# A change to a kernel

A Trainium2 kernel in raw Bass. Each change is traced through the code before it is run; then its result is given, and at the end why.

## The inputs

From the reference program:

~~~python
D_MODEL = 1024
BATCH = 1
SEQ = 2048
DEPTH = 1
DEC_BATCH = 8
DEC_SEQ = 8
PAST_LEN = 16384
PAGE_SIZE = 128
MIX_WIDTH = D_MODEL
CONV_WIDTH = MIX_WIDTH // 2
CONV_GROUPS = 8
CONV_K = 3
M_WIDTH = MIX_WIDTH - CONV_WIDTH
M_HEADS = 4
HEAD_DIM = M_WIDTH // M_HEADS
N_META = 16
CHUNK = 128
EPS = 1e-6
PROJ_SPLITS = [CONV_WIDTH, CONV_WIDTH, CONV_WIDTH, CONV_WIDTH,
               M_WIDTH, M_WIDTH, M_WIDTH, M_WIDTH, M_WIDTH,
               M_HEADS, M_HEADS]
PROJ_WIDTH = sum(PROJ_SPLITS)
kernel_name = 'hymba_conv_mlstm_decode_step'
_drawn_inputs = setup_inputs
def setup_inputs(seed: int = 0) -> dict:
    key = jax.random.key(seed)
    ks = jax.random.split(key, 16)
    f32 = jnp.float32
    return {
        'x_prompt': jax.random.normal(ks[0], (BATCH, SEQ, D_MODEL), f32),
        'x_sample': jax.random.normal(ks[1], (DEC_BATCH, DEC_SEQ, D_MODEL), f32),
        'state_conv': jax.random.normal(ks[2], (DEC_BATCH, CONV_K - 1, CONV_WIDTH), f32),
        'state_mlstm_c': 0.5 * jax.random.normal(ks[3], (DEC_BATCH, M_HEADS, HEAD_DIM, HEAD_DIM), f32),
        'state_mlstm_n': 0.5 * jax.random.normal(ks[4], (DEC_BATCH, M_HEADS, HEAD_DIM), f32),
        'state_mlstm_m': jax.random.normal(ks[5], (DEC_BATCH, M_HEADS), f32),
        'meta_tokens': jax.random.normal(ks[6], (N_META, D_MODEL), f32),
        'norm_gain': 1.0 + 0.05 * jax.random.normal(ks[7], (D_MODEL,), f32),
        'w_in': jax.random.normal(ks[8], (D_MODEL, PROJ_WIDTH), f32) * D_MODEL ** -0.5,
        'conv_w': jax.random.normal(ks[9], (CONV_K, CONV_WIDTH), f32) * CONV_K ** -0.5,
        'b_igate': 0.1 * jax.random.normal(ks[10], (M_HEADS,), f32),
        'b_fgate': jnp.linspace(3.0, 6.0, M_HEADS, dtype=f32) + 0.1 * jax.random.normal(ks[11], (M_HEADS,), f32),
        'mh_norm_gain': 1.0 + 0.05 * jax.random.normal(ks[12], (M_WIDTH,), f32),
        'w_out': jax.random.normal(ks[13], (MIX_WIDTH, D_MODEL), f32) * MIX_WIDTH ** -0.5,
        'final_norm_gain': 1.0 + 0.05 * jax.random.normal(ks[14], (D_MODEL,), f32),
    }
def setup_inputs(seed=0):
    import zlib
    import numpy as np
    out = dict(_drawn_inputs(seed))
    spreads = {}
    factors = {'meta_tokens': 2.695, 'mh_norm_gain': 5.424}
    for name, (base, spread) in spreads.items():
        noise = np.random.default_rng([zlib.crc32(name.encode()), seed]).standard_normal(out[name].shape)
        drawn = base * np.exp(spread * noise) if base else spread * noise
        out[name] = __import__('jax').numpy.asarray(drawn.astype(out[name].dtype))
    for name, factor in factors.items():
        out[name] = (out[name] * factor).astype(out[name].dtype)
    return out
~~~

## The kernel

This version passes the check below. Parts that the changes do not touch are left out, as marked.

~~~python
import concourse.bass as bass
from concourse import mybir
from contextlib import ExitStack
F32 = mybir.dt.float32
F16 = mybir.dt.float16
BF16 = mybir.dt.bfloat16
ALU = mybir.AluOpType
ACT = mybir.ActivationFunctionType
P = 128
D = 1024
KT = D // P
SEQ = 2048
# ... lines 13 to 15 left out
H = 4
CW = 512
NB, CH = 4, 4
BT = CH * P
NTOK = MIX + SEQ
# ... lines 21 to 24 left out
K, V, Q, GC, HC, GB, ZC, O, ZM = range(9)
NT = 9
TILE_COL = {GB: 0, GC: CW, HC: 2 * CW, ZC: 3 * CW, Q: 4 * CW, K: 5 * CW, V: 6 * CW, O: 7 * CW, ZM: 8 * CW}
# ... lines 28 to 41 left out
A11, A12, A22, S1, S2, S3, S4 = range(7)
# ... lines 43 to 48 left out
X_SQUARE = [{Q: 6, GC: 7, HC: 8, ZC: 9, O: 10}, {K: 11, V: 12, GC: 13, HC: 14}, {K: 15, V: 16}]
X_PARTS = [{Q: 5, GC: 6, HC: 7, GB: 8, O: 9, ZM: 10}, {V: 11, Q: 12, HC: 13, GB: 14}, {V: 15, Q: 16}]
# ... lines 51 to 53 left out
SPLIT_AT_HALF = {Q: (3, 4), GC: (5,), HC: (6,), GB: (7,), ZC: (8,)}
# ... lines 55 to 60 left out
def t1_uses(b, first):
    names = []
    for t in range(NT):
        names += {K: ["mix cols"] if b == 0 else [], Q: ["cols"]}.get(t, []) if first else []
        names += {Q: ["args"], GC: ["kv"], HC: ["score"], GB: ["num"], O: ["hT"]}.get(t, []) if b == 0 else []
# ... lines 66 to 84 left out
def nth(g, b):
    return g * NB + b
# ... lines 87 to 93 left out
    def mark(self, instruction, sem, value):
        self.last = (sem, value)
# ... lines 96 to 103 left out
def build(nc, x_prompt, x_sample, state_conv, state_c, state_n, state_m, meta, norm_gain, w_in, conv_w,
# ... lines 105 to 107 left out
    with ctx:
# ... lines 109 to 113 left out
        xTh, xTl = sb("xTh", [P, KT, NTOK], F16), sb("xTl", [P, KT, NTOK], F16)
# ... lines 115 to 154 left out
        dp = sb("dp", [P, BT])
        eh = sb("eh", [P, BT])
        kw = sb("kw", [P, BT])
        u, gcs, yc = sb("u", [P, BT + 2]), sb("gcs", [P, BT]), sb("yc", [P, BT])
        tz, to = sb("tz", [P, BT]), sb("to", [P, BT])
        ysum = sb("ysum", [P, 2, 4, P])
        G, zs = (ysum[:, i, :, :].rearrange("p o t -> p (o t)") for i in range(2))
# ... lines 162 to 165 left out
        ysumst = sb("ysumst", [P, 2, 4, 2, P], F16)
        rows = sb("rows", [P, MIX])
# ... lines 168 to 187 left out
        x_raw = [x[:, :] for x in xs] + [ysum[:, :, :, :].rearrange("p a o t -> p (a o t)"),
                                         ysumst[:, :, :, :, :].rearrange("p r o s t -> p (r o s t)").bitcast(F32), xmore[:, :]]
        early = [x[:, :].bitcast(F16) for x in (kf, qf, dp, eh, kw, yc, tz, to)]
# ... lines 191 to 195 left out
        yops = [[w_pair(Wh, Q), w_pair(Wl, Q), w_pair(Wh, HC), w_pair(Wl, HC)],
                [w_pair(Wh, ZC), w_pair(Wl, ZC), flat[2].bitcast(F16)[:, 0:YOPS * 2 * P], cs16[:, 0:YOPS * 2 * P]]]
        bank = [ctx.enter_context(nc.psum_tensor(f"bank{i}", [P, BT], F32)) for i in range(8)]
        PB, T0, T1, A, S, N = bank[0:2], bank[2], bank[3], bank[4], bank[5], bank[6:8]
# ... lines 200 to 205 left out
        xt_in = [sem(f"xt_in{i}") for i in range(3)]
# ... lines 207 to 211 left out
        x_high, x_low = sem("x_high"), sem("x_low")
# ... lines 213 to 237 left out
        y_sums, y_sums_high, y_sums_low, y_out_s = (
            sem(n) for n in ("y_sums", "y_sums_high", "y_sums_low", "y_out_s"))
# ... lines 240 to 259 left out
        def x_tokens(unit):
            return (0, MIX) if unit == 0 else (MIX + (unit - 1) * P, P)
        def x_high_rows(unit):
            return early[2 * unit] if unit < X_EARLY else x_late[:, (unit % 2) * D:(unit % 2 + 1) * D]
        def x_low_rows(unit):
            return early[2 * unit + 1] if unit < X_EARLY else x_raw[x_buffer(unit)].bitcast(F16)[:, 0:D]
# ... lines 266 to 270 left out
        def x_turned(eng, unit):
            eng.wait_ge(xt_in[unit % 3], 32 * (unit // 3 + 1))
# ... lines 273 to 280 left out
        def y_quarter(ap, m):
            return ap.rearrange("p (r m t) -> p r m t", r=2, m=2)[:, :, m, :]
# ... lines 283 to 301 left out
        def load_rows(queue, done, at, *parts):
            for src in parts:
# ... lines 304 to 307 left out
        def _(sp):
            def load_x(unit):
                i = x_buffer(unit)
                if unit == 0:
                    sp.dma_start(xs[0][0:META, :], meta).then_inc(x_in[0], 16)
                    sp.dma_start(xs[0][META:MIX, :], x_sample.rearrange("b t d -> (b t) d")).then_inc(x_in[0], 16)
                else:
                    if unit >= X_EARLY + 3:
                        x_turned(sp, unit - 3)
                    elif X_EARLY + 2 > unit >= X_EARLY:
                        sp.wait_ge(x_low, unit - X_EARLY + 1)
                    r = (unit - 1) * P
                    sp.dma_start(x_raw[i], x_prompt[0, r:r + P, :]).then_inc(x_in[i], 16)
            def turn_x(unit):
                tok, n = x_tokens(unit)
                if unit >= 3:
                    x_turned(sp, unit - 3)
                sp.wait_ge(x_high, unit + 1)
                sp.dma_start_transpose(xTh[:, :, tok:tok + n], x_high_rows(unit)[0:n, :]).then_inc(xt_in[unit % 3], 16)
                sp.wait_ge(x_low, unit + 1)
                sp.dma_start_transpose(xTl[:, :, tok:tok + n], x_low_rows(unit)[0:n, :]).then_inc(xt_in[unit % 3], 16)
            def next_w(t):
                sp.wait_ge(w_low, t - STAGES + 1)
                load_w(sp, 0, t)
            load_x(0)
            load_x(1)
            load_x(2)
            load_w(sp, 0, 0)
            load_x(3)
            load_x(4)
            for unit in range(X_EARLY):
                turn_x(unit)
            next_w(3)
            load_x(5)
            load_x(6)
            load_states(sp, 0)
            next_w(4)
            next_w(5)
            load_x(7)
            next_w(6)
# ... lines 348 to 355 left out
            for unit in range(XUNITS - 3, XUNITS):
                x_turned(sp, unit)
# ... lines 358 to 382 left out
            def load_operand(op):
                for part, w in enumerate((xTh, xTl)):
# ... lines 385 to 391 left out
            for third, ops in enumerate(((B_T1, B_T4), (B_T2, B_21), (B_T3, B_22))):
# ... lines 393 to 432 left out
        def _(pool):
# ... lines 434 to 446 left out
            def x_power(unit):
                n = MIX if unit == 0 else P
                pool.wait_ge(x_sq, unit + 1)
                pool.tensor_scalar(msx[0:n, unit:unit + 1], ssx[0:n, unit:unit + 1], 1.0 / D, EPS, ALU.mult, ALU.add).then_inc(x_ms, 1)
# ... lines 451 to 483 left out
                                        fill=NEG, base=-at, pattern=[[0, n]], channel_multiplier=1))
            step(pool.memset(segind[:, :], 1.0))
            step(pool.affine_select(out=segind[:, :], in_=segind[:, :], compare_op=ALU.is_ge, fill=0.0, base=-META,
                                    pattern=[[-DS, DB]], channel_multiplier=1))
            pool.affine_select(out=segind[:, :], in_=segind[:, :], compare_op=ALU.is_ge, fill=0.0, base=META + DS - 1,
                               pattern=[[DS, DB]], channel_multiplier=-1).then_inc(const2, 1)
            pool.wait_ge(const2, 1)
            x_power(5)
            for unit in range(6, 9):
                x_power(unit)
            def store_y(g, b, part):
                done, out = ((yc_low, y_out_c), (ym_low, y_out_m))[part]
                pool.wait_ge(done, nth(g, b) + 1)
                ops = y_ops[2 * b:2 * b + 2, bass.ds(g, 1), :, :].rearrange("r g p e -> p (r g) e")
                src = yst[:, part, :, :, :].rearrange("p (r m) s t -> p r (m s t)", r=2)
                if part:
                    pool.dma_start(ops[:, :, A12 * 2 * P:(A22 + 1) * 2 * P], src).then_inc(out, 16)
                else:
                    pool.dma_start(ops[:, :, 0:2 * P], src[:, :, 0:2 * P]).then_inc(out, 16)
            def y_operands(g, b):
                n = nth(g, b)
                for i, (op, x, y) in enumerate(((S1, y_quarter(yc[:, :], 1), y_quarter(dp[:, :], 1)),
                                                (S2, ysum[:, :, 0, :], y_quarter(yc[:, :], 0)),
                                                (S3, y_quarter(yc[:, :], 0), y_quarter(yc[:, :], 1)),
                                                (S4, y_quarter(dp[:, :], 0), ysum[:, :, 1, :]))):
                    pool.tensor_tensor(ysum[:, :, op - S1, :], x, y, ALU.add if op == S1 else ALU.subtract).then_inc(y_sums, 1)
                    pool.wait_ge(y_sums, n * 4 + (i + 1))
            def store_sums(g, b):
                pool.wait_ge(y_sums_high, nth(g, b) + 1)
                parts = ysumst[:, :, :, :, :].rearrange("p r o s t -> p (r o) s t")
                pool.tensor_tensor(parts[:, :, 1, :], ysum[:, :, :, :].rearrange("p r o t -> p (r o) t"), parts[:, :, 0, :],
                                   ALU.subtract).then_inc(y_sums_low, 1)
                pool.wait_ge(y_sums_low, nth(g, b) + 1)
                dst = y_ops[2 * b:2 * b + 2, bass.ds(g, 1), :, S1 * 2 * P:].rearrange("r g p e -> p (r g) e")
                pool.dma_start(dst, ysumst[:, :, :, :, :].rearrange("p r o s t -> p r (o s t)")).then_inc(y_out_s, 16)
            def output_sums(slab):
                pool.wait_ge(wo_in[slab % STAGES], slab_loads(slab))
                pool.wait_ge(wo_low, slab)
                raw, sums = w_raw(slab), wtmp
                b11, b12, b21, b22 = raw[:, 0, 0, :], raw[:, 0, 1, :], raw[:, 1, 0, :], raw[:, 1, 1, :]
                for op, x, y in ((B_T1, b12, b11), (B_T2, b22, sums[:, B_T1, :]), (B_T3, b22, b12), (B_T4, b21, sums[:, B_T2, :])):
                    pool.tensor_tensor(sums[:, op, :], x, y, ALU.subtract).then_inc(wo_sums, 1)
                    pool.wait_ge(wo_sums, 4 * slab + op + 1)
            def store_mixed(g, part):
                done, out = ((mx_yc_low, mx_out_c), (mx_ym_low, mx_out_m))[part]
                pool.wait_ge(done, g + 1)
                dst = y_mid[bass.ds(g + H * part, 1), :, :, 0:MIX].rearrange("k p s t -> p (k s) t")
                pool.dma_start(dst, ystm[:, part, :, :]).then_inc(out, 16)
            def pool_block(g, b, first):
                for unit in ((), (11, 12), (15, 16))[b] if first else ():
                    x_power(unit)
                if not (first and b == 0):
                    store_y(g if b else g - 1, b - 1 if b else NB - 1, 1)
                    y_operands(g if b else g - 1, b - 1 if b else NB - 1)
                for unit in ((), (13,), ())[b] if first else ():
                    x_power(unit)
                if not (first and b == 0):
                    store_sums(g if b else g - 1, b - 1 if b else NB - 1)
                for unit in ((), (14,), ())[b] if first else ():
                    x_power(unit)
                if b == 0:
                    pool.wait_ge(mx_ms, g + 1)
                    pool.tensor_tensor(hm[:, 4:5], hm[:, 3:4], halves[0:MIX, 0:1], ALU.pow).then_inc(mx_rs, 1)
                if first and b == 0:
                    x_power(9)
                if b == 0:
                    store_mixed(g, 0)
                if b == 1:
                    pool.wait_ge(mx_states, g + 1)
                    dst = c_s[:, bass.ds(g, 1), :, :].rearrange("b h d v -> d (b h) v")
                    pool.dma_start(dst, cs[:, :, 0:P]).then_inc(cs_out, 16)
                if (g, b) in SLAB_FIRST:
                    output_sums(SLAB_FIRST[g, b])
                store_y(g, b, 0)
                if (g, b) in SLAB_FIRST:
                    output_sums(SLAB_FIRST[g, b] + 1)
                if first and b == 0:
                    x_power(10)
                pool.wait_ge(h_ms, nth(g, b) + 1)
                pool.tensor_tensor(hrs[:, :], hms[:, :], halves[:, :], ALU.pow).then_inc(h_rs, 1)
                if b == 0:
                    store_mixed(g, 1)
                if b == NB - 1:
                    pool.wait_ge(s_free, nth(g, b) * 3 + 3)
                    pool.dma_start(c_p[0, bass.ds(g, 1), :, :].rearrange("h d v -> d (h v)"), cn[:, 0:P]).then_inc(cn_out, 16)
            for b in range(NB - 1):
                pool_block(0, b, True)
            for g in range(1, H):
                pool_block(g - 1, NB - 1, False)
                for b in range(NB - 1):
                    pool_block(g, b, False)
            pool_block(H - 1, NB - 1, False)
            store_y(H - 1, NB - 1, 1)
            y_operands(H - 1, NB - 1)
            def residuals(n):
                pool.wait_ge(r_in[n % 2], 32 * (n // 2 + 1))
                pool.wait_ge(p1_copied, n + 1)
                z1, z2 = Z[n % 2]
                for part in (z1[:, BT:D], z2[:, BT:D], z2[:, 0:BT]):
                    pool.tensor_tensor(part, part, p1s[n % 2], ALU.add).then_inc(x_plus, 1)
            def b_power(tile, n):
                pool.wait_ge(b_ms, tile + 1)
                pool.tensor_tensor(rsx[0:n, tile:tile + 1], msx[0:n, tile:tile + 1], halves[0:n, 0:1], ALU.pow).then_inc(b_rs, 1)
            def store_unit(n):
                for m in (1, 0):
                    b_power(1 + 2 * n + 1 - m, P)
                for m in (1, 0) if n < UNITS - 1 else ():
                    pool.wait_ge(b_out, 1 + 2 * n + 1 - m + 1)
                    r0 = (2 * n + m) * P
                    pool.dma_start(y_prompt[0, r0:r0 + P, :], Z[n % 2][m]).then_inc(b_store[n % 2], 16)
            residuals(0)
            store_sums(H - 1, NB - 1)
            pool.wait_ge(finals, 1)
# ... lines 597 to 620 left out
        def _(pe):
            mm = nc.tensor.matmul
            def split_product(out, wh, wl, k0, k1, tok, n):
                for k in range(k0, k1):
                    xh, xl = xTh[:, k, tok:tok + n], xTl[:, k, tok:tok + n]
# ... lines 626 to 629 left out
            def value_product(out, tok, n):
                for k in range(KT):
                    xh, xl = xTh[:, k, tok:tok + n], xTl[:, k, tok:tok + n]
# ... lines 633 to 640 left out
            def gates(units, tok, n, count):
                for unit in units:
                    x_turned(pe, unit)
                use_t1(count)
                for k in range(KT):
                    mm(T1[:, 0:n], Wg[:, k, :], xTh[:, k, tok:tok + n], start=(k == 0), stop=False)
                    last = mm(T1[:, 0:n], Wg[:, k, :], xTl[:, k, tok:tok + n], start=False, stop=(k == KT - 1))
# ... lines 648 to 662 left out
            def chunk(g, b, c, first):
                n = nth(g, b)
# ... lines 665 to 676 left out
                mm(out, dp[:, c * P:(c + 1) * P], v1[:, c, :], start=True, stop=False)
# ... lines 678 to 683 left out
            def at_half(g, b, t, first):
                n = nth(g, b)
# ... lines 686 to 701 left out
            def at_end(g, b, t, first):
                n = nth(g, b)
# ... lines 704 to 739 left out
            def mixed_end(g, b, t, first):
# ... lines 741 to 749 left out
                if t == HC:
# ... lines 751 to 766 left out
            def pe_block(g, b, first):
                for t in range(NT):
# ... lines 769 to 785 left out
                    elif first and b == 0 and t == K:
                        for c in range(CH):
# ... lines 788 to 793 left out
                            x_turned(pe, 1 + c)
# ... lines 795 to 818 left out
            for h in range(2):
# ... lines 820 to 822 left out
                for k, i, op in terms:
                    mm(SMP[h][:, :], ysmp[:, k, :], w_operand(xTh, i, op), start=(k == 0 and op == B_11), stop=False)
                    last = mm(SMP[h][:, :], ysmp[:, k, :], w_operand(xTl, i, op), start=False, stop=(k == KT - 1))
# ... lines 826 to 828 left out
            def product(n, bank_, y_op, w_op, start):
                for i in range(H):
                    y = yops[n % 2][i][:, y_op * 2 * P:(y_op + 1) * 2 * P]
                    yh, yl = y[:, 0:P], y[:, P:2 * P]
                    wh, wl = w_operand(xTh, i, w_op), w_operand(xTl, i, w_op)
# ... lines 834 to 847 left out
            for n in range(UNITS):
# ... lines 849 to 855 left out
                product(n, two, S2, B_T2, True)
                if n > 1:
                    pe.wait_ge(c12_out, n - 1)
                product(n, three, S1, B_T1, True)
# ... lines 860 to 863 left out
                product(n, two, S3, B_T3, False)
# ... lines 865 to 872 left out
                product(n, three, S4, B_22, False)
                if n == 0:
                    pe.wait_ge(finals, 1)
                    pe.wait_ge(smp_added, 1)
                    nc.tensor.transpose(T1[0:STATES_OUT, 0:P], par[:, 0:STATES_OUT], ident[:, :]).then_inc(t1_full, 1)
        @block.scalar
        def _(act):
            order = Order(act, act_step)
            did, mark, fn = order.did, order.mark, order.after(nc.scalar.activation)
            def x_square(unit):
                n, i = x_tokens(unit)[1], x_buffer(unit)
                act.wait_ge(x_in[i], 16 * x_loads(unit))
                mark(fn(junk[0:n, :], x_raw[i][0:n, :], ACT.Square, accum_out=ssx[0:n, unit:unit + 1]).then_inc(x_sq, 1), x_sq, unit + 1)
            def x_high_part(unit):
                n, i = x_tokens(unit)[1], x_buffer(unit)
                if unit >= X_EARLY + 2:
                    x_turned(act, unit - 2)
                elif unit >= X_EARLY:
                    act.wait_ge(x_low, 3)
                act.wait_ge(x_rs, unit + 1)
                mark(fn(x_high_rows(unit)[0:n, :], x_raw[i][0:n, :], ACT.Copy, scale=rsx[0:n, unit:unit + 1]).then_inc(x_high, 1), x_high, unit + 1)
            def gate_logits(unit, n, count):
                act.wait_ge(t1_full, count + 1)
                if unit > 1:
                    act.wait_ge(rows_ready, unit)
                mark(fn(gate_rows(unit, n)[0], T1[0:GR, 0:n], ACT.Identity, bias=biasg[:, :], scale=1.0 / WS).then_inc(g_logits, 1), g_logits, unit + 1)
            def gate_logs(unit, n):
                t = gate_rows(unit, n)[1]
                act.wait_ge(g_abs, unit + 1)
                mark(fn(t, t, ACT.Exp).then_inc(g_exp, 1), g_exp, unit + 1)
                mark(fn(t, t, ACT.Ln, bias=1.0).then_inc(g_ln, 1), g_ln, unit + 1)
            def columns_part(first_chunk, chunks_, n, count):
                act.wait_ge(t1_full, count + 1)
                src = T1[0:n, 0:64 * chunks_].rearrange("p (c k r) -> p c k r", k=2, r=32)[:, :, :, 0:H]
                for kind in range(2):
                    did(fn(cols[0:n, first_chunk:first_chunk + chunks_, kind, :], src[:, :, kind, :], ACT.Exp))
                if first_chunk == 0:
                    out = decs[:, :, :]
                else:
                    out = cols[:, first_chunk:first_chunk + chunks_, 2, :]
# ... lines 913 to 919 left out
            def split_w(g, t):
                act.wait_ge(w_gained, g * NT + (t + 1))
                mark(fn(Wh[:, t, :, :], wst[t % STAGES][:, :, :], ACT.Copy, scale=WS).then_inc(w_high, 1), w_high, g * NT + (t + 1))
            def copy(out, src, scale):
                return fn(out, src, ACT.Copy, scale=scale)
            def mixed_start(g, b, t, first):
                count = t0(g, b, ("mix", t), first)
                src = T0[:, 0:MIX]
                if t in (HC, GB):
# ... lines 929 to 948 left out
            def heads_high(g, b, count):
                n = nth(g, b)
                act.wait_ge(t0_free, count + 1)
                act.wait_ge(y_out_m, (n - 1) * 16)
                mark(fn(yst[:, 1, :, 0, :], chunks(dp[:, :]), ACT.Copy).then_inc(ym_high, 1), ym_high, n)
            def sums_high(g, b):
                n = nth(g, b)
                act.wait_ge(y_sums, 4 * n)
                act.wait_ge(y_out_s, (n - 1) * 16)
                mark(fn(ysumst[:, :, :, 0, :].rearrange("p r o t -> p (r o) t"), ysum[:, :, :, :].rearrange("p r o t -> p (r o) t"),
                        ACT.Copy).then_inc(y_sums_high, 1), y_sums_high, n)
            def at_half(g, b, t, first):
# ... lines 961 to 968 left out
                if first:
# ... lines 970 to 973 left out
                    for tile in SPLIT_AT_HALF.get(t, ()) if b == 0 else ():
                        split_w(0, tile)
# ... lines 976 to 979 left out
            def evacuate(g, b, t):
                n = nth(g, b)
                i, left = evacuations(g, b, t)
                src, free = PB[i][:, :], p_free[i]
                if t in (HC, GB):
# ... lines 985 to 1004 left out
            def at_end(g, b, t, first):
                n = nth(g, b)
                if t == Q:
# ... lines 1008 to 1010 left out
                    else:
                        act.wait_ge(ym_low, n)
                        act.wait_ge(y_sums, 4 * n)
                        act.wait_ge(a_full, n * 3 + 1)
                    for out, src, kind, free, value in ((eh, A, 4, a_free, n * 3 + 1), (dp, dp, 3, dp_ready, n + 1 - NB)) if g else (
                            (dp, A, 3, a_free, n * 3 + 1), (eh, N[0], 4, e_ready, n + 1)):
# ... lines 1017 to 1027 left out
                if t == ZC:
                    act.wait_ge(yc_ready, n + 1)
                    act.wait_ge(y_out_c, n * 16)
                    mark(fn(yst[:, 0, :, 0, :], chunks(yc[:, :]), ACT.Copy).then_inc(yc_high, 1), yc_high, n + 1)
# ... lines 1032 to 1061 left out
            def act_block(g, b, first, following):
# ... lines 1063 to 1068 left out
                for t in range(NT):
# ... lines 1070 to 1074 left out
                    if following == "weights" and t:
                        act.wait_ge(tile_done, nth(g, b) * NT + t)
                        split_w(g + 1, t - 1)
# ... lines 1078 to 1080 left out
                    if g and b == 0 and t == K:
                        act.wait_ge(tile_done, g * NB * NT)
                        split_w(g, ZM)
                    if (g, b) in SLAB_FIRST and t in (HC, O):
# ... lines 1085 to 1087 left out
            act.dma_start(wgst[:, :, :], w_in[:, IG_COL:IG_COL + 2 * H].rearrange("(k p) c -> p k c", p=P)).then_inc(gate_in, 16)
            x_square(0)
            x_square(1)
            act.wait_ge(bias_clear, 1)
            act.dma_start(biasg[0:H, :], b_fgate.rearrange("(h o) -> h o", o=1)).then_inc(bias_in, 16)
            act.dma_start(biasg[32:GR, :], b_igate.rearrange("(h o) -> h o", o=1)).then_inc(bias_in, 16)
            act.dma_start(sm0[:, :], state_m.rearrange("b h -> h b")).then_inc(bias_in, 16)
            x_high_part(0)
            act.wait_ge(const, 1)
            act.wait_ge(g_gained, 1)
            did(fn(Wg[:, :, 0:H], wgst[:, :, H:2 * H], ACT.Copy, scale=WS))
            mark(fn(Wg[:, :, 32:GR], wgst[:, :, 0:H], ACT.Copy, scale=WS).then_inc(g_high, 1), g_high, 1)
            x_high_part(1)
            x_square(2)
            x_square(3)
            load_w(act, 0, 1)
            x_square(4)
            x_high_part(2)
            load_w(act, 0, 2)
            x_high_part(3)
            load_rows(act, states_in, 0, state_n.rearrange("b h p -> (b h) p"), state_conv.rearrange("b j (h p) -> (b j h) p", p=P))
            split_w(0, 0)
            x_high_part(4)
            act.wait_ge(bias_in, 16 * 3)
            gate_logits(0, MIX, 1)
            mixed_start(0, 0, K, True)
            gate_logs(0, MIX)
            split_w(0, 1)
            split_w(0, 2)
            gate_logits(1, BT, 3)
            gate_logs(1, BT)
            x_square(X_EARLY)
            for b in range(NB - 1):
                act_block(0, b, True, None)
            for g in range(1, H):
                act_block(g - 1, NB - 1, False, "weights")
                for b in range(NB - 1):
                    act_block(g, b, False, None)
            act_block(H - 1, NB - 1, False, None)
            heads_high(H, 0, t0(H, 0, "hT", False) - t0_uses(0, False).index("hT"))
            def b_square(tile, z, n):
                mark(fn(junk[0:n, :], z, ACT.Square, accum_out=ssx[0:n, tile:tile + 1]).then_inc(b_sq, 1), b_sq, tile + 1)
# ... lines 1130 to 1148 left out
        def _(dve):
            order = Order(dve, dve_step)
            did, mark = order.did, order.mark
            tt, ts, stt, scan, copy, reciprocal, memset = (order.after(op) for op in (
# ... lines 1153 to 1156 left out
            def gain_w(g, t):
                dve.wait_ge(w_in_s[t % STAGES], g * (16 * NT // STAGES) + 16 * (t // STAGES + 1))
                w = wst[t % STAGES][:, :, :]
                mark(tt(w, w, wide(gain, P), ALU.mult).then_inc(w_gained, 1), w_gained, g * NT + (t + 1))
            def x_low_part(unit):
                n, x = x_tokens(unit)[1], x_raw[x_buffer(unit)]
                dve.wait_ge(x_high, unit + 1)
                mark(stt(x_low_rows(unit)[0:n, :], x[0:n, :], rsx[0:n, unit:unit + 1], x_high_rows(unit)[0:n, :], ALU.mult, ALU.subtract)
                     .then_inc(x_low, 1), x_low, unit + 1)
            def gate_abs(unit, n):
# ... lines 1167 to 1169 left out
                mark(stt(both, T1[64:64 + GR, 0:n], 1.0 / WS, both, ALU.mult, ALU.add).then_inc(t1_free, 1), t1_free, count + 1)
                f = both[0:H, :]
                mark(stt(t, f, -1.0, f, ALU.mult, ALU.min).then_inc(g_abs, 1), g_abs, unit + 1)
            def gate_scan(unit, tok, n):
# ... lines 1174 to 1177 left out
                did(stt(log, f, 0.0, t, ALU.min, ALU.subtract))
                if unit:
                    did(scan(bcum[:, :], restart, log, 0.0, ALU.mult, ALU.add))
                else:
                    did(scan(bcum[:, 0:MIX], remix[:, :], log, 0.0, ALU.mult, ALU.add))
                if unit > 1:
                    dve.wait_ge(t1_free, COLS_COUNTS[unit - 1] + 1)
                did(tt(a, both[32:GR, :], bcum[:, 0:n], ALU.subtract))
                if unit:
# ... lines 1187 to 1189 left out
                    did(scan(mrow[:, :], carry, a, mst[:, first_chunk:first_chunk + 1], ALU.add, ALU.max))
                    did(tt(mst[:, first_chunk + 1:first_chunk + 1 + CH], ends, chunks(mrow[:, :])[:, :, P - 1], ALU.add))
                else:
                    did(scan(mrow[:, 0:META], a[:, 0:META], a[:, 0:META], mst[:, 0:1], ALU.max, ALU.max))
                    did(tt(mst[:, 1:2], bcum[:, META - 1:META], mrow[:, META - 1:META], ALU.add))
            def gate_turn(unit, tok, n):
# ... lines 1196 to 1198 left out
                if unit == 0:
                    did(copy(t, a))
                    did(tt(samples(t)[:, :, 0], samples(t)[:, :, 0], sm0[:, :], ALU.max))
                    did(scan(mrow[:, META:MIX], forget[:, :], t[:, META:MIX], 0.0, ALU.add, ALU.max))
                else:
                    dve.wait_ge(t1_free, COLS_COUNTS[unit - 1] + 1)
                if unit:
                    k = CH
                    before = mst[:, 1 + CH * (unit - 1):1 + CH * unit]
                    did(tt(chunks(trr[32:GR, :]), chunks(a), wide(ends, P), ALU.subtract))
                    did(tt(drl[:, k * H:2 * k * H].rearrange("p (c h) -> p c h", h=H), wide(before, H), each_head(k), ALU.mult))
                else:
                    k, before = DB, sm0[:, :]
                    did(ts(rows[96:96 + H, 0:META], mrow[:, 0:META], -1.0, None, ALU.mult))
                    did(tt(samples(rows[96:96 + H, :]), wide(before, DS), samples(mrow), ALU.subtract))
                    did(ts(trr[32:GR, 0:META], a[:, 0:META], mrow[:, META - 1:META], None, ALU.subtract))
                    did(tt(samples(trr[32:GR, :]), samples(a), wide(ends, DS), ALU.subtract))
                    did(copy(rows[64:64 + H, :], mrow[:, 0:n]))
                did(stt(trr[0:H, 0:n], bcum[:, 0:n], -1.0, mrow[:, 0:n], ALU.mult, ALU.subtract))
                did(tt(rl[:, 0:k], before, ends, ALU.subtract))
                if unit == 0:
                    did(tt(smn[:, :], samples(bcum)[:, :, DS - 1], ends, ALU.add))
                mark(tt(drl[:, 0:k * H].rearrange("p (c h) -> p c h", h=H), wide(rl[:, 0:k], H), each_head(k), ALU.mult)
                     .then_inc(rows_ready, 1), rows_ready, unit + 1)
            def gate_parts(tok):
                block_of, rest = slice(tok, tok + BT), lf[:, :]
                did(copy(mparts[0:H, block_of], mrow[:, :]))
                did(tt(rest, mrow[:, :], mparts[0:H, block_of], ALU.subtract))
                did(copy(mparts[32:GR, block_of], rest))
                did(tt(mparts[64:64 + H, block_of], rest, mparts[32:GR, block_of], ALU.subtract))
            def each_head(segments):
                return selh[0:H, :].unsqueeze(1).broadcast_to([H, segments, H])
            def split_w(g, t):
                dve.wait_ge(w_high, g * NT + (t + 1))
                mark(stt(Wl[:, t, :, :], wst[t % STAGES][:, :, :], WS, Wh[:, t, :, :], ALU.mult, ALU.subtract).then_inc(w_low, 1), w_low, g * NT + (t + 1))
# ... lines 1234 to 1237 left out
            def conv(out, g, tap):
                did(ts(out, tap(0), cwt[:, bass.ds(g, 1), 0], None, ALU.mult))
                for j in (1, 2):
                    did(stt(out, tap(j), cwt[:, bass.ds(g, 1), j], out, ALU.mult, ALU.add))
            def mixed_start(g, b, t, first):
# ... lines 1243 to 1247 left out
                if t == HC:
# ... lines 1249 to 1259 left out
                if t == ZC:
                    dve.wait_ge(mx_tanh_zc, g + 1)
                    mark(stt(zsm[:, :], tzm[:, :], 1.0, src, ALU.add, ALU.mult).then_inc(t0_free, 1), t0_free, at + 1)
                    dve.wait_ge(t0_free, at + 1)
                    mark(stt(ycm[:, :], ycm[:, :], 0.5 / WS, zsm[:, :], ALU.mult, ALU.mult).then_inc(mx_yc, 1), mx_yc, g + 1)
                if t == ZM:
                    dve.wait_ge(t0_free, t0(g, b, ("mix", O), first) + 1)
                    did(ts(tom[:, :], tom[:, :], 1.0, mhg[:, bass.ds(g, 1)], ALU.add, ALU.mult))
                    dve.wait_ge(mx_tanh_zm, g + 1)
                    mark(stt(zsm[:, :], tzm[:, :], 1.0, src, ALU.add, ALU.mult).then_inc(t0_free, 1), t0_free, at + 1)
                    dve.wait_ge(t0_free, at + 1)
                    mark(stt(Gm[:, :], tom[:, :], 0.25 / WS, zsm[:, :], ALU.mult, ALU.mult).then_inc(mx_g, 1), mx_g, g + 1)
                    dve.wait_ge(mx_g, g + 1)
                    dve.wait_ge(t1_full, t1(g, b, "hT", first) + 1)
                    mark(tt(ymm[:, :], T1[:, 0:MIX], Gm[:, :], ALU.mult).then_inc(t1_free, 1), t1_free, t1(g, b, "hT", first) + 1)
            def heads_out(g, b, at):
                n = nth(g, b)
                dve.wait_ge(t0_full, at + 1)
                dve.wait_ge(g_done, n)
                mark(tt(dp[:, :], T0[:, :], G[:, :], ALU.mult).then_inc(t0_free, 1), t0_free, at + 1)
                dve.wait_ge(ym_high, n)
                dve.wait_ge(ym_high, n)
                mark(tt(yst[:, 1, :, 1, :], chunks(dp[:, :]), yst[:, 1, :, 0, :], ALU.subtract).then_inc(ym_low, 1), ym_low, n)
            def update(g, b, c):
                n = nth(g, b)
                kv, full, free = ((A, a_full, a_free), (S, s_full, s_free))[c % 2]
                dve.wait_ge(full, n * 3 + (2 + c // 2))
                mark(stt(cn[:, :], cn[:, :], sel[:, c, 2:3], kv[:, 0:DV1], ALU.mult, ALU.add).then_inc(free, 1), free, n * 3 + (2 + c // 2))
            def at_half(g, b, t, first):
                n = nth(g, b)
                if t == V and not (first and b == 0):
                    heads_out(g, b, t0(g, b, "hT", first))
                if t == Q:
                    if first:
                        select(g, b, first)
                    dve.wait_ge(t0_full, t0(g, b, "kT", first) + 1)
                    mark(tt(chunks(kw[:, :]), chunks(T0[:, :]), wide(sel[:, :, 1], P), ALU.mult).then_inc(t0_free, 1), t0_free, t0(g, b, "kT", first) + 1)
                if t == GC and b == 0:
                    dve.wait_ge(t1_free, t1(g, b, "args", first) + 1)
                    mark(tt(qdiag, samples(ehm), samples(qfm), ALU.mult).then_inc(mx_q, 1), mx_q, g + 1)
                if t == ZC:
                    if b == 0:
                        dve.wait_ge(cn_meta, g + 1)
                    else:
                        dve.wait_ge(s_free, n * 3)
                    update(g, b, 0)
                if first and b == 0:
                    for tile in SPLIT_AT_HALF.get(t, ()):
                        if STAGES < tile < NT - 1:
                            gain_w(0, tile + 1)
                        split_w(0, tile)
                if t == O:
                    dve.wait_ge(s_free, n * 3 + 2)
                    update(g, b, 2)
            def gate_chain(b, t):
                if t == SCAN_AT[b]:
                    gate_scan(b + 2, tok0(b + 1), BT)
                if t == TURN_AT[b] and t < ZM:
                    gate_turn(b + 2, tok0(b + 1), BT)
            def evacuate(g, b, t):
                n = nth(g, b)
                i, left = evacuations(g, b, t)
                src, free = PB[i][:, :], p_free[i]
                if t == HC:
                    dve.wait_ge(y_sums, 4 * n)
# ... lines 1325 to 1331 left out
                    mark(ts(yc[:, :], u[:, 0:BT], cwt[:, bass.ds(g, 1), 0], None, ALU.mult).then_inc(gc_used, 1), gc_used, n + 1)
                    dve.wait_ge(gc_used, n + 1)
                    did(stt(yc[:, :], u[:, 1:1 + BT], cwt[:, bass.ds(g, 1), 1], yc[:, :], ALU.mult, ALU.add))
                    did(stt(yc[:, :], u[:, 2:2 + BT], cwt[:, bass.ds(g, 1), 2], yc[:, :], ALU.mult, ALU.add))
                    if b == NB - 1:
                        did(pick(cpo[:, bass.ds(g, 1), :].rearrange("p o j -> p (o j)"), u[:, BT:BT + 2]))
                if t == GB:
                    dve.wait_ge(tile_done, n * NT + (t + 1))
                    mark(stt(yc[:, :], src, 1 / WS, yc[:, :], ALU.mult, ALU.mult).then_inc(free, 1), free, left + 1)
                if t == ZC:
# ... lines 1342 to 1344 left out
                    dve.wait_ge(y_sums_low, n)
                    mark(stt(zs[:, :], tz[:, :], 1.0, src, ALU.add, ALU.mult).then_inc(free, 1), free, left + 1)
                    dve.wait_ge(free, left + 1)
                    mark(stt(yc[:, :], yc[:, :], 0.5 / WS, zs[:, :], ALU.mult, ALU.mult).then_inc(yc_ready, 1), yc_ready, n + 1)
                if t == ZM:
                    j, before = evacuations(g, b, O)
                    dve.wait_ge(p_free[j], before + 1)
                    did(ts(to[:, :], to[:, :], 1.0, mhg[:, bass.ds(g, 1)], ALU.add, ALU.mult))
                    dve.wait_ge(tanh_zm, n + 1)
                    mark(stt(zs[:, :], tz[:, :], 1.0, src, ALU.add, ALU.mult).then_inc(free, 1), free, left + 1)
                    dve.wait_ge(free, left + 1)
                    mark(stt(G[:, :], to[:, :], 0.25 / WS, zs[:, :], ALU.mult, ALU.mult).then_inc(g_done, 1), g_done, n + 1)
            def select(g, b, first):
                n = nth(g, b)
# ... lines 1359 to 1379 left out
            def at_end(g, b, t, first):
                n = nth(g, b)
                if t == K and not first:
                    select(g, b, first)
                if t == Q:
                    if g:
                        dve.wait_ge(a_full, n * 3 + 1)
                        dve.wait_ge(y_sums, 4 * n)
                        mark(tt(chunks(dp[:, :]), chunks(A[:, :]), maskb[:, :].unsqueeze(1).broadcast_to([P, CH, P]), ALU.add)
# ... lines 1389 to 1392 left out
                    mark(tt(eh[:, :], eh[:, :], qf[:, :], ALU.mult).then_inc(q_scaled, 1), q_scaled, n + 1)
                if t == GC:
# ... lines 1395 to 1399 left out
                    mark(tt(dp[:, :], dp[:, :], S[:, :], ALU.mult).then_inc(s_free, 1), s_free, n * 3 + 1)
                if t == ZC:
# ... lines 1402 to 1404 left out
                    mark(tt(yst[:, 0, :, 1, :], chunks(yc[:, :]), yst[:, 0, :, 0, :], ALU.subtract).then_inc(yc_low, 1), yc_low, n + 1)
                if t == O:
# ... lines 1407 to 1416 left out
                    did(tt(den[:, :], den[:, :], sel[:, :, 0], ALU.max))
                    mark(reciprocal(rec[:, :], den[:, :]).then_inc(rec_ready, 1), rec_ready, n + 1)
                    dve.wait_ge(h_sq, n + 1)
                    mark(ts(hms[:, :], hss[:, :], 1.0 / P, EPS, ALU.mult, ALU.add).then_inc(h_ms, 1), h_ms, n + 1)
                    dve.wait_ge(h_rs, n + 1)
                    did(tt(hf[:, :], rec[:, :], hrs[:, :], ALU.mult))
                    for i in range(2):
                        nv = N[i][:, 0:2 * DV1].rearrange("p (c v) -> p c v", c=2)[:, :, 0:P]
                        last = tt(eh[:, 2 * P * i:2 * P * (i + 1)].rearrange("p (c v) -> p c v", c=2), nv,
# ... lines 1426 to 1429 left out
                if b == 1 and t in (V, Q, GC):
# ... lines 1431 to 1433 left out
                    for i in range(i0, i1):
                        ins = stt(cs[:, i, :], cs[:, i, :], dselm[:, i:i + 1], T1[:, (i - i0) * DV1:(i - i0 + 1) * DV1], ALU.mult, ALU.add)
# ... lines 1436 to 1453 left out
            def mixed_end(g, b, t, first):
# ... lines 1455 to 1458 left out
                if t == HC:
                    at = t1(g, b, "score", first)
                    dve.wait_ge(t1_full, at + 1)
                    mark(tt(dpm[:, :], dpm[:, :], T1[0:MIX, 0:MIX], ALU.mult).then_inc(t1_free, 1), t1_free, at + 1)
                if t == HC:
                    dve.wait_ge(t0_free, t0(g, b, ("mix", V), first) + 1)
                    mark(tt(v1x[:, :, :], v1m[:, :].unsqueeze(1).broadcast_to([MIX, DB, DV1]), wide(segind[:, :], DV1), ALU.mult)
                         .then_inc(mx_v_wide, 1), mx_v_wide, g + 1)
                if t == GB:
# ... lines 1468 to 1473 left out
                    did(tt(hm[:, 0:1], hm[:, 0:1], selm[:, 0:1], ALU.max))
                    mark(reciprocal(hm[:, 1:2], hm[:, 0:1]).then_inc(mx_rec, 1), mx_rec, g + 1)
                    dve.wait_ge(mx_sq, g + 1)
                    mark(ts(hm[:, 3:4], hm[:, 2:3], 1.0 / P, EPS, ALU.mult, ALU.add).then_inc(mx_ms, 1), mx_ms, g + 1)
                    dve.wait_ge(mx_rs, g + 1)
                    did(tt(hm[:, 5:6], hm[:, 1:2], hm[:, 4:5], ALU.mult))
                    mark(ts(hnm[:, :], T1[0:MIX, 0:P], hm[:, 5:6], None, ALU.mult).then_inc(t1_free, 1), t1_free, at + 1)
                if t == ZC:
                    dve.wait_ge(mx_yc_high, g + 1)
                    mark(tt(ystm[:, 0, 1, :], ycm[:, :], ystm[:, 0, 0, :], ALU.subtract).then_inc(mx_yc_low, 1), mx_yc_low, g + 1)
                if t == ZM:
                    dve.wait_ge(mx_ym_high, g + 1)
                    mark(tt(ystm[:, 1, 1, :], ymm[:, :], ystm[:, 1, 0, :], ALU.subtract).then_inc(mx_ym_low, 1), mx_ym_low, g + 1)
            def output_low(slab):
                raw, (high, low) = w_raw(slab), wparts
                dve.wait_ge(wo_high, slab + 1)
                did(stt(low[:, B_11, :], raw[:, 0, 0, :], WS, high[:, B_11, :], ALU.mult, ALU.subtract))
                did(stt(low[:, B_21:B_22 + 1, :], raw[:, 1, :, :], WS, high[:, B_21:B_22 + 1, :], ALU.mult, ALU.subtract))
                mark(stt(low[:, 0:4, :], wtmp, WS, high[:, 0:4, :], ALU.mult, ALU.subtract).then_inc(wo_low, 1), wo_low, slab + 1)
            def dve_block(g, b, first, following):
                for t in range(NT):
# ... lines 1495 to 1502 left out
                    if b == 0 and t == HC:
# ... lines 1504 to 1509 left out
                    if following == "weights" and t:
# ... lines 1511 to 1513 left out
                        split_w(g + 1, t - 1)
                    if g and b == 0 and t == K:
                        split_w(g, ZM)
                    if (g, b) in SLAB_FIRST and t in (GB, ZM):
                        output_low(SLAB_FIRST[g, b] + (t == ZM))
            GATE_COUNTS = [1, 3] + [t1(0, b, "gates", True) for b in range(NB - 1)]
            COLS_COUNTS = ([t1(0, 0, "mix cols", True)] + [t1(0, b, "cols", True) for b in range(NB - 1)] +
                           [t1(0, NB - 2, "next cols", True)])
            dve.wait_ge(const, 1)
            did(memset(selh[:, :], 0.0))
            for q in range(4):
                did(copy(selh[32 * q:32 * q + H, :], ident[32 * q:32 * q + H, 32 * q:32 * q + H]))
            did(copy(identb[:, :], ident[:, :]))
            did(ts(seln[:, :], selh[:, :], -1.0, None, ALU.mult))
            dve.wait_ge(t1_full, 1)
            mark(copy(par[:, STATES_OUT:], T1[:, 0:PARAMS]).then_inc(t1_free, 1), t1_free, 1)
            dve.wait_ge(gate_in, 16)
            mark(tt(wgst[:, :, :], wgst[:, :, :], wide(gain, 2 * H), ALU.mult).then_inc(g_gained, 1), g_gained, 1)
            x_low_part(0)
            dve.wait_ge(g_high, 1)
            did(stt(Wg[:, :, 64:64 + H], wgst[:, :, H:2 * H], WS, Wg[:, :, 0:H], ALU.mult, ALU.subtract))
            mark(stt(Wg[:, :, 96:96 + H], wgst[:, :, 0:H], WS, Wg[:, :, 32:GR], ALU.mult, ALU.subtract).then_inc(g_low, 1), g_low, 1)
            x_low_part(1)
            gain_w(0, 0)
            x_low_part(2)
            x_low_part(3)
            split_w(0, 0)
            x_low_part(4)
            dve.wait_ge(bias_in, 16 * 3)
            gate_abs(0, MIX)
            gain_w(0, 1)
            gain_w(0, 2)
            dve.wait_ge(rows_const, 1)
            gate_scan(0, 0, MIX)
            dve.wait_ge(t1_full, 3)
            mark(copy(par[:, 0:STATES_IN], T1[:, 0:STATES_IN]).then_inc(t1_free, 1), t1_free, 3)
            split_w(0, 1)
            gate_abs(1, BT)
            gate_turn(0, 0, MIX)
            split_w(0, 2)
            gate_scan(1, MIX, BT)
            gate_turn(1, MIX, BT)
            for b in range(NB - 1):
                dve_block(0, b, True, None)
            for g in range(1, H):
                dve_block(g - 1, NB - 1, False, "weights")
                for b in range(NB - 1):
                    dve_block(g, b, False, None)
            dve_block(H - 1, NB - 1, False, None)
            n_last = NB * H
            heads_out(H, 0, t0(H, 0, "hT", False) - t0_uses(0, False).index("hT"))
            mark(memset(den[:, 0:1], 0.0).then_inc(finals, 1), finals, 1)
            def b_mean(tile, n):
                dve.wait_ge(b_sq, tile + 1)
                mark(ts(msx[0:n, tile:tile + 1], ssx[0:n, tile:tile + 1], 1.0 / D, EPS, ALU.mult, ALU.add).then_inc(b_ms, 1), b_ms, tile + 1)
            def b_final(tile, z, n):
                dve.wait_ge(b_rs, tile + 1)
                mark(stt(z, z, rsx[0:n, tile:tile + 1], fgain[0:n, :], ALU.mult, ALU.mult).then_inc(b_out, 1), b_out, tile + 1)
            def add_bank(z, bank_, done, value):
                mark(stt(z, bank_, 1 / WS, z, ALU.mult, ALU.add).then_inc(done, 1), done, value)
            n = DB * DS
            dve.wait_ge(smp_r_in, 16)
            for h in range(2):
                dve.wait_ge(smp_full, h + 1)
                z = zsmp[0:n, h * BT:(h + 1) * BT]
                add_bank(z, SMP[h][0:n, :], smp_added, 2 * h + 1)
                dve.wait_ge(smp_added, 2 * h + 1)
                add_bank(z, SMP[h][n:2 * n, :], smp_added, 2 * h + 2)
            dve.wait_ge(fg_in, 16)
            for n in range(UNITS):
                z1, z2 = Z[n % 2]
# ... lines 1585 to 1629 left out
def kernel(**inputs):
# ... lines 1631 to 1640 left out
    for i, shape in enumerate(_OUTS):
# ... lines 1642 to 1646 left out
~~~

## The check

Each version is built for the chip and then run in the instruction-level simulator with its race detector on. The run must end, and the outputs must be finite and agree with the reference within bounds. A version can fail by a data race, a semaphore race, a deadlock, NaN or inf, wrong values, a read of memory that it has not written, or a refusal by the build. The simulator fills memory that was never written with NaN and refuses most reads of bytes that still belong to an earlier tile. The race detector takes semaphore waits and drains, with what follows from them, as order. Queue order serves between TensorE's matmuls and transposes, except in the row-tile case below; on another engine it does not order a compute instruction's write after an earlier compute instruction's read, whatever the distance. It also counts as data races, when nothing orders them, two engines on one PSUM bank and 32-partition quadrant, reads included; two matmuls from different row tiles of one tiling mode into one bank and quadrant; and two Pool instructions in which different Q7 cores both read or both write the same 16 partitions, the cores being counted from each operand's start partition. A wait on an engine's compute instruction covers its earlier compute instructions. Most reads of SBUF or PSUM bytes last written under another tensor's name are refused, padding included.

## Change 1, to the kernel above

~~~diff
--- before.py
+++ after.py
@@ -324,8 +324,9 @@
                     x_turned(sp, unit - 3)
                 sp.wait_ge(x_high, unit + 1)
                 sp.dma_start_transpose(xTh[:, :, tok:tok + n], x_high_rows(unit)[0:n, :]).then_inc(xt_in[unit % 3], 16)
-                sp.wait_ge(x_low, unit + 1)
-                sp.dma_start_transpose(xTl[:, :, tok:tok + n], x_low_rows(unit)[0:n, :]).then_inc(xt_in[unit % 3], 16)
+                if unit not in (2, 3):
+                    sp.wait_ge(x_low, unit + 1)
+                    sp.dma_start_transpose(xTl[:, :, tok:tok + n], x_low_rows(unit)[0:n, :]).then_inc(xt_in[unit % 3], 16)
             def next_w(t):
                 sp.wait_ge(w_low, t - STAGES + 1)
                 load_w(sp, 0, t)
@@ -891,6 +892,12 @@
                     act.wait_ge(x_low, 3)
                 act.wait_ge(x_rs, unit + 1)
                 mark(fn(x_high_rows(unit)[0:n, :], x_raw[i][0:n, :], ACT.Copy, scale=rsx[0:n, unit:unit + 1]).then_inc(x_high, 1), x_high, unit + 1)
+            def turn_low(unit):
+                tok, n = x_tokens(unit)
+                if unit >= 3:
+                    x_turned(act, unit - 3)
+                act.wait_ge(x_low, unit + 1)
+                act.dma_start_transpose(xTl[:, :, tok:tok + n], x_low_rows(unit)[0:n, :]).then_inc(xt_in[unit % 3], 16)
             def gate_logits(unit, n, count):
                 act.wait_ge(t1_full, count + 1)
                 if unit > 1:
@@ -1104,10 +1111,12 @@
             x_square(4)
             x_high_part(2)
             load_w(act, 0, 2)
+            split_w(0, 0)
             x_high_part(3)
+            turn_low(2)
             load_rows(act, states_in, 0, state_n.rearrange("b h p -> (b h) p"), state_conv.rearrange("b j (h p) -> (b j h) p", p=P))
-            split_w(0, 0)
             x_high_part(4)
+            turn_low(3)
             act.wait_ge(bias_in, 16 * 3)
             gate_logits(0, MIX, 1)
             mixed_start(0, 0, K, True)
@@ -1536,8 +1545,8 @@
             x_low_part(1)
             gain_w(0, 0)
             x_low_part(2)
+            split_w(0, 0)
             x_low_part(3)
-            split_w(0, 0)
             x_low_part(4)
             dve.wait_ge(bias_in, 16 * 3)
             gate_abs(0, MIX)
~~~

### Trace

1. Hunks in order.
 - SP `turn_x`: for units 2 and 3 the `x_low` wait and the low transpose into `xTl` are dropped.
 - ACT gains `turn_low(unit)`: it waits `x_turned(unit - 3)` for unit 3 and `x_low >= unit + 1`, then transposes into `xTl` with 16 on `xt_in[unit % 3]`.
 - ACT prologue: `split_w(0, 0)` moves before `x_high_part(3)`; `turn_low(2)` follows `x_high_part(3)`; `turn_low(3)` follows `x_high_part(4)`.
 - DVE prologue: `split_w(0, 0)` moves between `x_low_part(2)` and `x_low_part(3)`.

2. Which buffers? The printed line of `early` lists eight members (kf, qf, dp, eh, kw, yc, tz, to), two per unit. Unit 2 is high in kw and low in yc; unit 3 is high in tz and low in to. With n = 128, each low transpose has source [128, 1024] F16 and destination [128, 8, n] in SBUF. The element is 2 bytes and the partition count a multiple of 16. The Trainium skill (DMA: Bandwidth & Descriptors) allows a plain DMA transpose from SP or ACT, so the operands are legal on the ACT queue.

3. Is every xTl column still written? The SP loop turns units 0, 1 and 4 fully and 2 and 3 high only. ACT supplies low 2 and low 3. `unit not in (2, 3)` leaves later units whole. Nothing is missing or written twice.

4. Does the low source exist when ACT reads it? `turn_low(2)` waits `x_low >= 3`, raised by `x_low_part(2)` on its completion. `turn_low(3)` waits `x_low >= 4`. Both writes are ordered before the DMA reads.

5. Semaphore counts. For unit 2, `xt_in[2]` receives 16 from SP and 16 from ACT, in either order. The visible waiters use `32 * (2 // 3 + 1)` = 32, which neither DMA meets alone. Unit 5's increments come only after SP `x_turned(2)`, hence after 32. For `xt_in[0]`, unit 0 gives 32. SP's high 3 waits for 32, and ACT's low 3 does too through `x_turned(act, 0)`. The next wait is 64 = 32 + 16 + 16, and unit 6 on SP waits for 64. Could a unit 3 increment stand in for unit 0's? Both issuers hold until all 32 have arrived, so no.

6. Consumers and reuse. PE calls `x_turned(pe, 1 + c)` and the `gates` waits, and these cover both queues. Before operands overwrite xTh and xTl, SP waits the last three units, and each of those was preceded by its unit - 3, so the chain reaches 2 and 3. Are yc and to overwritten too soon? yc is first computed in the conv of block 0, and to is a gate buffer used near O and ZM. Both sit behind PE products over tokens of units 1 to 4, which needed the 32 and 64 counts. No overwrite can precede the ACT transposes.

7. Deadlock on the prologue.
 - ACT: `x_high_part(2)`, `load_w(act, 0, 2)`, then `split_w(0, 0)` needs `w_gained >= 1`.
 - DVE: `gain_w(0, 0)` comes after `x_low_part(1)`, needing `x_high >= 2` (ACT gave it earlier) and the SP load of tile 0. It proceeds.
 - DVE `x_low_part(2)` needs `x_high >= 3`, given before ACT's split. DVE `split_w(0, 0)` needs `w_high >= 1`, given by ACT without further DVE help.
 - ACT `x_high_part(3)` needs only `x_rs >= 4`, from squares already issued. `turn_low(2)` needs `x_low >= 3`, already ahead of DVE's split.
 - DVE `x_low_part(3)` needs `x_high >= 4`, which precedes `turn_low(2)`.
 - ACT `x_high_part(4)` needs `x_rs >= 5`; `x_square(4)` precedes it. `turn_low(3)` needs `x_low >= 4` and unit 0 turned.
 - SP: turn 3 needs unit 0 turned and `x_high >= 4`; `next_w(3)` needs `w_low >= 1` (with STAGES 3). No edge leads back, so no cycle appears.

8. What did the removed SP waits protect? SP formerly held `x_low >= 5` after the loop. Now it still holds `x_low >= 5`, from unit 4. `load_x(5)` has its own wait for 1. `load_x(6)` has its own wait for 2. Does it overwrite a buffer whose low part is unfinished? `x_buffer` is left out. Before it, `next_w(3)` waits `w_low >= 1`, and DVE now raises that after `x_low_part(2)`; a wait covers earlier DVE work, so `x_low` 3 follows. If unit 6 took unit 2's buffer, it would be covered. If it took unit 3's buffer, it would be covered too, by `x_low >= 5`.

9. Is unit 3's buffer plausible for unit 6? Unit 5 waits for unit 0's low part, unit 6 for unit 1's, and unit 8 waits `x_turned(5)`. That pattern is a rotation of three in which unit 6 takes unit 1's place. Unit 3's is out of pattern. This closes on inference, as the line is not printed. `load_states(sp, 0)` also keeps the implied wait; its destinations are left out.

10. The moved splits. `load_w(sp, 0, 3)` overwrites wst[0] after `w_low >= 1`, which DVE raises after reading Wh and wst[0], itself after ACT's `w_high`. Tiles 1 and 2 are untouched. `mark` values follow their own semaphores (`w_high` 1, `x_high` 4), so the Order chain names the true last instruction.

11. Two transposing streams. Nothing orders SP's high 3 against ACT's low 2, nor low 3 against SP's transposes of unit 4. The Trainium skill (DMA: Bandwidth & Descriptors) says two such streams in flight can silently corrupt both destinations on the chip. Does the stated check see it? Their bytes are disjoint: high 3 reads tz and writes xTh, low 2 reads yc and writes xTl. The check names PSUM banks, row tiles and Q7 cores as extra races, not the crossbar. It is a real hardware hazard, but by that description an instruction-level simulation gives correct values.

12. `load_rows` is now behind `turn_low(2)` on ACT. Its consumer waits `states_in`, and `turn_low(2)` depends on nothing from that consumer, so this is only delay.

13. Weighing: every visible data edge, count and wait closes. The riskiest new access is ACT's low transpose sharing `xt_in` with SP, closed by `x_turned` asking for the full 32 and by `x_turned(act, unit - 3)`. Residual risks are the hidden `x_buffer(6)` or `load_states` targets (a data race), and a check on concurrent transposes. The forecast is a pass in this check, though the version would be unsafe on silicon.

Verdict before the run: it passes the check (chance of passing: 70 in 100).

### Result

The version failed with a data race.

~~~text
RaceCondition: Serialization hazard (transpose DMA then transpose DMA): the earlier instruction completes at semaphore $112 >= 32 and engine Activation has only waited for $112 >= 0 when the current instruction issues; two descriptor streams (different issuing engines or SWDGE queues) may have crossbar transposes in flight at the same time. On trn2 both complete with status ok while whole source rows can land in the wrong columns of both destinations. Make that engine wait for the value the earlier instruction completes at, its full completion count: a smaller count, or waiting only until the earlier instruction has issued, is not enough.
Earlier instruction:
I-62 :  SP DmaTransposeAnt wait:S[x_low]>=1 out=[dt.float16@xTl_set:[[17024, 128], [2128, 8], [1, 80]]] in=[dt.float16@qf_set:[[1024, 80], [1, 1024]]] tile_src_rows=16 tile_src_cols=128  update:S[xt_in0]+=16
Current instruction:
I-8666 : ACT DmaTransposeAnt wait:S[x_low]>=3 out=[dt.float16@xTl_set+208:[[17024, 128], [2128, 8], [1, 128]]] in=[dt.float16@yc_set:[[1024, 128], [1, 1024]]] tile_src_rows=16 tile_src_cols=128  update:S[xt_in2]+=16
~~~

## Trying a fix

Step 11 found this hazard, but not this pair: SP's I-62, unit 0's low transpose completing at 32 on $112, is unordered against ACT's I-8666, `turn_low(2)`, with ACT at 0. A repair needs full-count waits in both directions, for units 2 and 3 alike.

~~~diff
--- before.py
+++ after.py
@@ -325,5 +325,7 @@
                 sp.wait_ge(x_high, unit + 1)
                 sp.dma_start_transpose(xTh[:, :, tok:tok + n], x_high_rows(unit)[0:n, :]).then_inc(xt_in[unit % 3], 16)
-                if unit not in (2, 3):
+                if unit in (2, 3):
+                    x_turned(sp, unit)
+                else:
                     sp.wait_ge(x_low, unit + 1)
                     sp.dma_start_transpose(xTl[:, :, tok:tok + n], x_low_rows(unit)[0:n, :]).then_inc(xt_in[unit % 3], 16)
@@ -895,6 +897,7 @@
             def turn_low(unit):
                 tok, n = x_tokens(unit)
-                if unit >= 3:
-                    x_turned(act, unit - 3)
+                for before in range(unit):
+                    x_turned(act, before)
+                act.wait_ge(xt_in[unit % 3], 32 * (unit // 3) + 16)
                 act.wait_ge(x_low, unit + 1)
                 act.dma_start_transpose(xTl[:, :, tok:tok + n], x_low_rows(unit)[0:n, :]).then_inc(xt_in[unit % 3], 16)
~~~

ACT waits for units 0 and 1 at 32 and high 2 at 16, later for high 3 at 48. SP waits for 32 after high 2 and 64 after high 3, so the streams alternate. SP's last wait also implies x_low 4 before load_x(6) and load_states. Each awaited transpose needs only work issued earlier, so no cycle shows. Left-out lines and an unforeseen second hazard remain the risk. Chance of passing: 88 in 100.

The patched version passed the check.

The run confirms that the waits in both directions clear the hazard without a deadlock; the patched version was not run on a chip. The patch cures the fault and leaves both low transposes on ACT. It gives up any overlap between the two queues' transposes of units 2 and 3. For unit 3, the loop's repeated waits on units 0 and 1 add nothing. No run tested either hunk alone.

## Why change 1 failed

The Trainium skill (DMA: Bandwidth & Descriptors) makes transposes issued from SP and from ACT two streams, and the later one must wait for the earlier one's full completion count; disjoint bytes do not help. Before the change `turn_x` issued the high and low transposes of these units from SP, so they formed one stream. On trn2 an overlap can silently put source rows into wrong columns of both destinations.

The trace in hindsight. Step 11 reached the hazard and cited the right rule, then closed it with "The check names PSUM banks, row tiles and Q7 cores as extra races, not the crossbar". It took the absence of a name in a list to mean that the race detector ignores transpose streams.

The pair it named, high 3 against low 2, is also unordered, but the detector reported an earlier one, low 0 against low 2. Step 11 had thus found the hazard, but not the pair in the message. Listing ACT's own waits for unit 2 would have exposed it, since `if unit >= 3:` skips `x_turned` there. Step 2's operand check and step 4 hold, yet neither legal operands nor `x_low >= 3` orders ACT's stream after SP's transposes.

Step 9 closed unit 6's buffer on a pattern although `x_buffer` is left out. The pass of the patched version does not settle it, because SP's waits before `load_x(6)` imply `x_low` 4 whichever buffer it takes.

Step 13 then forecast a pass for a version that it called unsafe. Its claim that every visible wait closes is false, because the full-count waits that the rule in step 11 asks for are missing. The `x_turned(act, unit - 3)` that it leaned on runs only for unit 3.

To carry over. When a DMA transpose moves from one issuing engine to another, check at every switch between the streams, in both directions, that the later stream's next transpose waits for the earlier stream's full completion count, even where the buffers are disjoint. Do not discount such a documented chip hazard because the list of checks omits its name.
